# A change to a kernel

A Trainium2 kernel in Tile. Each change is traced through the code before it is run; then its result is given, and at the end why.

## The inputs

From the reference program:

~~~python
D_MODEL = 1024
BATCH = 1
SEQ = 256
DEPTH = 1
CHUNK = 64
D_MIX = 2 * D_MODEL
SSD_WIDTH = D_MIX // 2
SSD_HEAD_DIM = 64
SSD_HEADS = SSD_WIDTH // SSD_HEAD_DIM
SSD_GROUPS = 2
SSD_HPG = SSD_HEADS // SSD_GROUPS
SSD_STATE = 128
SSD_CONV = 4
SSD_CONV_CH = SSD_WIDTH + 2 * SSD_GROUPS * SSD_STATE
SC_WIDTH = D_MIX - SSD_WIDTH
SC_GROUP_DIM = 64
SC_GROUPS = SC_WIDTH // SC_GROUP_DIM
SC_CONV = 3
IN_COLS = SSD_WIDTH + SSD_CONV_CH + SSD_HEADS + 3 * SC_WIDTH
N_EXPERT_GROUPS = 4
EXPERTS_PER_GROUP = 8
N_EXPERTS = N_EXPERT_GROUPS * EXPERTS_PER_GROUP
TOP_K_IN_GROUP = 2
D_FF_EXPERT = D_MODEL // 2
EXPERT_BLOCK = 128
EPS = 1e-6
D_MIX_2 = D_MODEL
D_LRU = D_MIX_2 // 2
LRU_BLOCKS = 8
LRU_BLOCK = D_LRU // LRU_BLOCKS
CONV_WIDTH = 4
LRU_C = 8.0
GLA_HEADS = 4
GLA_DV = (D_MIX_2 - D_LRU) // GLA_HEADS
GLA_DK = GLA_DV // 2
GLA_K = GLA_HEADS * GLA_DK
GLA_V = GLA_HEADS * GLA_DV
GATE_RANK = 16
GATE_TAU = 16.0
D_FF = ((8 * D_MODEL // 3 + 255) // 256) * 256
def setup_inputs(seed=0):
    out = dict(first_inputs(seed))
    for name, value in second_inputs(seed + 1).items():
        if name != "x":
            out[name + "_2"] = value
    return out
def setup_inputs(seed=0):
    import zlib
    import numpy as np
    out = dict(_drawn_inputs(seed))
    spreads = {}
    factors = {'norm1_2': 2.931,
     'lru_ba_2': 42.729,
     'lru_bi_2': 33.63,
     'gla_b_alpha_2': 8.0,
     'gla_norm_2': 6.733,
     'norm2_2': 4.272,
     'final_norm_2': 7.755,
     'conv_b_2': 4.27}
    for name, (base, spread) in spreads.items():
        noise = np.random.default_rng([zlib.crc32(name.encode()), seed]).standard_normal(out[name].shape)
        drawn = base * np.exp(spread * noise) if base else spread * noise
        out[name] = __import__('jax').numpy.asarray(drawn.astype(out[name].dtype))
    for name, factor in factors.items():
        out[name] = (out[name] * factor).astype(out[name].dtype)
    return out
~~~

## The kernel

This version passes the check below. Parts that the changes do not touch are left out, as marked.

~~~python
from collections import deque
from contextlib import ExitStack
import concourse.bass as bass
import concourse.tile as tile
from concourse import mybir
from concourse._compat import with_exitstack
F32 = mybir.dt.float32
F32R = mybir.dt.float32r
I32 = mybir.dt.int32
BF16 = mybir.dt.bfloat16
AF = mybir.ActivationFunctionType
ALU = mybir.AluOpType
AX = mybir.AxisListType
PSUM = bass.MemoryType.PSUM
D = 1024
T = 256
NE = 32
CAP = 32
EPS = 1e-6
# ... lines 20 to 27 stand in the diff
EPOOL = ()
HTT = (250, 250, 251, 256)
NF = 22
MAGIC = float(0x5F3759DF)
LOG1P = (1.0, -0.4999990165233612, 0.3332996368408203, -0.24954134225845337, 0.1967593878507614,
# ... lines 33 to 43 left out
def kernel_body(ctx: ExitStack, tc: tile.TileContext, *aps, dbg=None, stage=9):
    nc = tc.nc
    A = dict(zip(_INS, aps))
    out = aps[len(_INS)]
    V, S, P, G = nc.vector, nc.scalar, nc.tensor, nc.gpsimd
    def dump(name, t):
        if dbg and name in dbg:
            nc.sync.dma_start(dbg[name], t)
    const = ctx.enter_context(tc.tile_pool(name="const", bufs=1, reuse_waits="tile"))
    ring = ctx.enter_context(tc.tile_pool(name="ring", bufs=RING))
# ... lines 54 to 60 stand in the diff
    h = big.tile([128, 2, D], F32, name="h")
    nc.sync.dma_start(h[:, 0, :], x_in[:, 0, :])
    nc.scalar.dma_start(h[:, 1, :], x_in[:, 1, :])
    iot = work.tile([128, 128], I32, name="iot")
    G.iota(iot, pattern=[[1, 128]], base=0, channel_multiplier=-1)
    ident = const.tile([128, 128], F32, name="ident")
    V.tensor_scalar(ident, iot, 0.0, None, op0=ALU.is_equal)
    identb = const.tile([128, 128], BF16, name="identb")
    V.tensor_scalar(identb, iot, 0.0, None, op0=ALU.is_equal)
    after = const.tile([128, 128], BF16, name="after")
    V.tensor_scalar(after, iot, 0.0, -1.0e30, op0=ALU.is_lt, op1=ALU.mult)
# ... lines 72 to 74 left out
    V.tensor_scalar(strict, iot, 0.0, None, op0=ALU.is_gt)
# ... lines 76 to 117 left out
            return ring.tile(shape, F32, name="raw", tag="raw")
# ... lines 119 to 147 left out
    G.iota(wfirst, pattern=[[-1, NE]], base=NE, channel_multiplier=0, allow_small_or_imprecise_dtypes=True)
    slots = const.tile([128, 128], F32, name="slots")
    G.iota(slots, pattern=[[1, 128]], base=-FAR, channel_multiplier=0, allow_small_or_imprecise_dtypes=True)
# ... lines 151 to 156 left out
    wa2 = const.tile([128, 4, 64], F32, name="wa2")
    wi2 = const.tile([128, 4, 64], F32, name="wi2")
# ... lines 159 to 182 left out
    def rsqrt_of(v, y, tmp, steps=3):
        V.tensor_scalar(tmp.bitcast(I32), v.bitcast(I32), 1, None, op0=ALU.logical_shift_right)
# ... lines 185 to 189 left out
    HALF = [(a, n, slice(n * 512, (n + 1) * 512)) for a in range(2) for n in range(2)]
    def rstd_chain(v, y, t):
        V.tensor_scalar(t.bitcast(I32), v.bitcast(I32), 1, None, op0=ALU.logical_shift_right)
# ... lines 193 to 199 left out
    def to_channels(src, tiles, hi, lo, quarters=((0, 0), (0, 1), (1, 0), (1, 1))):
# ... lines 201 to 211 left out
    def across_mm(dg, dst, p):
        P.matmul(p, ones, dg.rearrange("p a b -> p (a b)"), start=True, stop=True)
        S.activation(dst, p, AF.Copy)
# ... lines 215 to 218 left out
    def row_products(po, i, n, act, w, held, hold, order, done=None):
# ... lines 220 to 222 left out
        for a, j in order:
            ts, ns = slice(a * 128, (a + 1) * 128), slice(j * 512, (j + 1) * 512)
            for m, ((yh, yl), (wh, wl)) in enumerate(held):
                end = i == n - 1 and m == len(held) - 1
                P.matmul(po[a, j], yh[:, ts], wh[:, 0, ns], start=(i == 0), stop=False)
                P.matmul(po[a, j], yh[:, ts], wl[:, 0, ns], start=False, stop=False)
                P.matmul(po[a, j], yl[:, ts], wh[:, 0, ns], start=False, stop=end)
# ... lines 230 to 235 left out
        def tensor_tensor(self, *args, **kw):
            self.op = args, kw
# ... lines 238 to 240 left out
    def hilo(src, shape, bufs=4):
# ... lines 242 to 246 left out
        S.activation(hv, src, AF.Copy)
        lo_on[0].tensor_tensor(lv, src, hv.bitcast(F32), op=ALU.subtract)
        return hv, lv
    def stacked(dst, src, n):
        S.activation(dst[:n], src, AF.Copy)
        V.tensor_tensor(dst[32:32 + n], src, dst[:n].bitcast(F32), op=ALU.subtract)
# ... lines 253 to 257 left out
    cur = [0]
    def at(i, f, *args):
        due.setdefault(i, []).append((f, args))
    def later(n, f, *args):
        at(cur[0] + n, f, *args)
    pre = {}
    def at_pre(i, f, *args):
        pre.setdefault(i, []).append((f, args))
    def later_pre(n, f, *args):
        at_pre(cur[0] + n, f, *args)
    def run_units(units, ahead=2, ready=(), pool=lambda i: False):
        n = len(units)
        ready = list(ready)
        while len(ready) < min(ahead, n):
            ready.append(units[len(ready)][0]())
        prev = None
        for i in range(n):
            cur[0] = i
            lo_on[0] = G if pool(i + ahead) else V
            for f, args in pre.pop(i, []):
                f(*args)
            if len(ready) <= i + ahead < n:
                ready.append(units[i + ahead][0]())
            res = units[i][1](ready[i])
            ready[i] = None
            if prev:
                prev()
            for f, args in due.pop(i, []):
                f(*args)
            prev = (lambda f=units[i][2], r=res: f(r)) if units[i][2] else None
        lo_on[0] = V
        cur[0] = n
        if prev:
            prev()
        while due or pre:
            cur[0] = min([*due, *pre])
            for f, args in pre.pop(cur[0], []) + due.pop(cur[0], []):
                f(*args)
    def log1p_steps(u, acc):
        return [lambda: V.tensor_scalar(acc, u, LOG1P[-1], None, op0=ALU.mult)] + [
            lambda c=c: V.scalar_tensor_tensor(acc, acc, c, u, op0=ALU.add, op1=ALU.mult) for c in LOG1P[-2::-1]]
    def softplus_parts(x, dst, u):
        S.activation(u, x, AF.Abs)
        S.activation(u, u, AF.Exp, scale=-1.0)
        for f in log1p_steps(u, dst):
            f()
    def conv_taps(dst, o, w, n):
        S.activation(dst, o, AF.Copy, scale=w(n - 1))
# ... lines 306 to 308 left out
    wg, wu, wd = A["w_gate"][0], A["w_up"][0], A["w_down"][0]
    EW, EP = {}, {}
    eloads = deque([(0, "g"), (0, "u")])
    for e in range(1, NE):
# ... lines 313 to 318 stand in the diff
        src = (wg if m == "g" else wu)[e].rearrange("(k p) c -> p k c", p=128)
        for t, k0, n in parts:
            nc.sync.dma_start(t, src[:, k0:k0 + n, :])
            for i in range(0, n, 2):
                EP[e, (0 if m == "g" else 4) + (k0 + i) // 2] = t[:, i:i + 2, :]
    def load_expert():
        if eloads:
            e, m = eloads.popleft()
# ... lines 327 to 332 stand in the diff
                more_raw(None, 0)
        elif not (skip and skip.pop()):
            load_next2()
    wo2, wfi, wfo = A["w_out_2"][0], A["w_ffn_in_2"][0], A["w_ffn_out_2"][0]
    skip = [1, 1, 0, 0]
    R2 = {}
    loads2 = deque([("kq", 1024), ("lx", 0), ("v", 1536), ("lg", 512), ("g", 2048), (("wo", 0), 0), (("wo", 1), 0)])
    for c in range(11):
        loads2.append((("fi", c), 0))
# ... lines 342 to 344 left out
    def load_next2():
        if loads2:
            nm, c0 = loads2.popleft()
            if nm[0] == "wo":
                R2[nm] = raw_rows(wo2, 4 * nm[1])
            elif nm[0] == "fo":
                R2[nm] = raw_rows(wfo, 4 * nm[1], min(4, NF - 4 * nm[1]))
            elif nm[0] == "fi":
                t = R2[nm] = raw_tile([128, 8, 2, 256])
# ... lines 354 to 356 left out
            elif nm == "kq":
                t = R2[nm] = raw_tile([128, 8, 512])
                for c in (256, 0):
                    nc.sync.dma_start(t[:, :, c:c + 256], wcols("w_in_2", c0 + c, 256))
            else:
                R2[nm] = raw_cols("w_in_2", c0)
    def piece_split(e, j):
        src = EP[e, j] if (e, j) in EP else EW[e, "g" if j < 4 else "u"][:, 2 * (j % 4):2 * (j % 4) + 2, :]
        return hilo(src, (2, 512))
# ... lines 366 to 372 left out
    pend = deque([("bc", 2048), ("xs0", 1024), ("xs1", 1536),
                  ("c0", 3600), ("v0", 4624), ("b0", 2576), ("c1", 4112), ("v1", 5136), ("b1", 3088),
                  ("z0", 0), ("z1", 512), (2, None), (3, None), (0, None), (1, None)])
# ... lines 376 to 383 left out
    with ExitStack() as pp:
        psp = pp.enter_context(tc.tile_pool(name="psA0", bufs=1, space=PSUM, reuse_waits="tile"))
# ... lines 386 to 388 left out
        S.activation(small.tile([128, 1], F32, name="one"), ones[:, 0:1], AF.Sqrt)
        sq4, v, y = [small.tile([128, 2, 2], F32, name="sq4")] + [small.tile([128, 2], F32, name=n) for n in "vy"]
        for a, n, ns in HALF:
            if n:
                V.scalar_tensor_tensor(xn[:, a, ns], h[:, a, ns], 1.0, h[:, a, ns], op0=ALU.mult, op1=ALU.mult,
                                       accum_out=sq4[:, a, n:n + 1])
            else:
                S.activation(xn[:, a, ns], h[:, a, ns], AF.Square, accum_out=sq4[:, a, n:n + 1])
        V.tensor_tensor(v, sq4[:, :, 0], sq4[:, :, 1], op=ALU.add)
        V.tensor_scalar(v, v, 1.0 / D, EPS, op0=ALU.mult, op1=ALU.add)
        t = small.tile([128, 2], F32, name="t")
# ... lines 400 to 402 left out
        V.tensor_tensor(t, y, y, op=ALU.mult)
        V.tensor_tensor(t, t, v, op=ALU.mult)
        V.scalar_tensor_tensor(y, t, 1.5, y, op0=ALU.add, op1=ALU.mult)
        for a, n, ns in HALF:
            V.scalar_tensor_tensor(xn[:, a, ns], h[:, a, ns], y[:, a:a + 1], gmix[:, ns], op0=ALU.mult, op1=ALU.mult)
        keep_warm(psp, 9)
        early = []
        for i, q in enumerate(A_MAJOR):
            to_channels([xn[:, a, :] for a in range(2)],
                        lambda a, n: psp.tile([128, 4, 128], F32, name="tp", tag="tp", bufs=4), hnh, hnl, [q])
            if i in (0, 3):
                lo_on[0] = V if i else G
                early.append(hilo(R["bc"][:, :, len(early) * 128:len(early) * 128 + 128], (8, 128)))
    ps = psum_a.enter_context(tc.tile_pool(name="psA", bufs=1, space=PSUM, reuse_waits="tile"))
    sums = ps.tile([64, T], F32, name="sums")
    def col_unit(src, c0, after, m=128, tag="mm"):
        def sp():
            return hilo(src()[:, :, c0:c0 + m], (8, m))
        def mm(w):
            o = ps.tile([128, T], F32, name="mm", tag=tag, bufs={"mm": 3, "op": 2, "pp": 2}.get(tag, 1))
            for k in range(8):
                mm3(o[:m], w[0][:, k, :], w[1][:, k, :], hnh[:, k, :], hnl[:, k, :], k == 0, k == 7)
            return o
        return sp, mm, after
# ... lines 427 to 432 left out
    def narrow_unit(src, after, tag="mm"):
        def mm(w):
            o = ps.tile([128, T], F32, name="mm", tag=tag, bufs=3 if tag == "mm" else 1)
# ... lines 436 to 493 left out
    def after_xbc(dst, t):
        def f(o):
            acc = work.tile([128, T], F32, name="cacc", bufs=2)
# ... lines 497 to 624 left out
    def src(nm):
        return lambda: R[nm]
    gains = []
    units = [col_unit(src("bc"), t * 128, after_xbc(bc[:, t, :], 8 + t)) for t in range(4)]
# ... lines 629 to 657 left out
    def split_rows(m, g):
# ... lines 659 to 665 left out
        js = slice(4 * g, 4 * g + 4)
        src = (xs, sc)[m][:, js, :]
        S.activation(yhi[m][:, js, :], src, AF.Copy)
        V.tensor_tensor(ylo[m, g], src, yhi[m][:, js, :].bitcast(F32), op=ALU.subtract)
    held = []
    def add_rows(a, n):
        ns = slice(n * 512, (n + 1) * 512)
        V.tensor_tensor(h[:, a, ns], h[:, a, ns], po[a, n], op=ALU.add)
# ... lines 674 to 678 left out
    def route(a, n=None):
# ... lines 680 to 687 left out
        pt = ps.tile([128, 4, 128], F32, name="tp", tag=("mm", "tp", "mm", "yp")[2 * a + n], bufs=(3, 1, 3, 1)[2 * a + n])
# ... lines 689 to 693 left out
        else:
            S.activation(d, pt, AF.Copy)
    def row_unit(k, i):
        def sp():
            return hilo(R[k // 4][:, k % 4:k % 4 + 1, :], (1, D))
        def mm(w):
            if i == 0:
                for a, n, tag, bufs in ((0, 0, "acb", 2), (0, 1, "acb", 2), (1, 0, "yp", 1), (1, 1, "mm", 3)):
# ... lines 702 to 706 left out
        return sp, mm, None
    korder = list(range(8, 16)) + list(range(8))
    units += [row_unit(k, i) for i, k in enumerate(korder)]
    at(46, lambda: load_parts(*odd[0], [(work.tile([128, 4, 512], F32, name="rawx", tag="sc"), 0, 4)]))
    at(53, lambda: load_parts(*odd[0], [(work.tile([128, 2, 512], F32, name="rawx", tag="scc"), 4, 2),
                                        (big.tile([128, 2, 512], F32, name="rawx", tag="gain", bufs=2), 6, 2)]))
    first, early = early, []
    for j in range(2):
        at(len(units) - 3 + j, lambda j=j: early.append(piece_split(0, j)))
    at(48, lambda: S.activation(small.tile([128, 1], F32, name="one"), ones[:, 0:1], AF.Sqrt))
    run_units(units, ready=first)
    ss = small.tile([128, 2], F32, name="ss")
    L = [ROUTED[a] for a in range(2)]
    keep_warm(ps, WARM, "tp")
    pa.close()
    dump("h1", h)
# ... lines 723 to 725 left out
    def block2_consts():
        lam = cols2[:, c_lam:c_lam + 4]
        t1_, t2_ = [small.tile([128, 4], F32, name=f"lam{i}") for i in range(2)]
# ... lines 729 to 732 left out
        gains.append(gain_rows("final_norm", nc.gpsimd))
        V.tensor_tensor(gc, cols2[:, c_fn:c_fn + 8], cols2[:, c_n1:c_n1 + 8], op=ALU.mult)
    moe = ExitStack()
    mo = moe.enter_context(tc.tile_pool(name="mo", bufs=1, reuse_waits="tile"))
# ... lines 737 to 742 left out
    mx = mx_stack.enter_context(tc.tile_pool(name="mx", bufs=1, reuse_waits="tile"))
    mr_stack = ExitStack()
    more_raw(mr_stack.enter_context(tc.tile_pool(name="mr", bufs=1, reuse_waits="tile")), 2)
# ... lines 746 to 748 left out
    for a in range(2):
        G.tensor_tensor(xn[:, a, :], h[:, a, :], gains[0], op=ALU.mult)
    sq = mx.tile([128, D], F32, name="sq", tag="xse0")
    for a in range(2):
# ... lines 753 to 758 stand in the diff
    S.activation(small.tile([128, 1], F32, name="one"), ones[:, 0:1], AF.Exp)
    put_off = PutOff()
    lo_on[0] = put_off
    early.append(piece_split(0, 3))
    lo_on[0] = V
    def rstd():
        V.reciprocal(rs, t)
        G.tensor_tensor(t, rs, rs, op=ALU.mult)
        G.tensor_tensor(t, t, v, op=ALU.mult)
        G.tensor_scalar(t, t, -0.5, 1.5, op0=ALU.mult, op1=ALU.add)
        G.tensor_tensor(rs, rs, t, op=ALU.mult)
        for n in range(2):
            for a in range(2):
                x = xn[:, a, n * 512:(n + 1) * 512]
                S.activation(x, x, AF.Copy, scale=rs[:, a:a + 1])
# ... lines 774 to 817 left out
    V.tensor_tensor(d, m2, m1, op=ALU.subtract)
    for a in range(2):
        S.activation(ex[:, a, :], ex[:, a, :], AF.Exp, scale=rs[:, a:a + 1], accum_out=gw[:, a, :])
        S.activation(d[:, a, :], d[:, a, :], AF.Exp, scale=rs[:, a:a + 1])
    S.activation(small.tile([128, 1], F32, name="one"), ones[:, 0:1], AF.Silu)
# ... lines 823 to 828 left out
        V.tensor_scalar(g1, d, 1.0, None, op0=ALU.add)
        V.tensor_tensor(g1, g1, gw, op=ALU.mult)
        V.reciprocal(g1, g1)
        V.tensor_tensor(g2, g1, d, op=ALU.mult)
# ... lines 833 to 837 left out
    with ExitStack() as pp:
        OT, OG, CT = {}, {}, {}
        def slots_of(g):
            o = mx.tile([128, 2, 128], F32, name="oh", bufs=1)
# ... lines 842 to 845 left out
        def slots_back(g):
            o = mx.tile([128, 2, 128], F32, name="ohg", bufs=1)
# ... lines 848 to 851 left out
        def slots_turn(g):
# ... lines 853 to 855 left out
            c = mx.tile([128, 2, 128], F32R, name="ct")
            S.activation(c, p, AF.Copy)
# ... lines 858 to 860 left out
            gs = mx.tile([128, 1], F32, name="gs", bufs=2)
# ... lines 862 to 865 left out
        HS, SG = {}, {}
        def gather(g, hf):
            if g == 0:
                p = ps.tile([128, 4, 128], F32, name="gp", tag="mm", bufs=3)
# ... lines 870 to 876 left out
            ks = slice(4 * hf, 4 * hf + 4)
            if hf == 0:
                XS[g] = mx.tile([128, 8, 256], F32R, name="xse", tag=f"xse{g % 2}")
            xv = XS[g][:, ks, :].rearrange("p k (e q) -> p k e q", q=64)
            src = p.rearrange("p k (e c) -> p k e c", e=4)
            S.activation(xv[:, :, :, 0:32], src, AF.Copy)
            V.tensor_tensor(xv[:, :, :, 32:64], src, xv[:, :, :, 0:32].bitcast(F32), op=ALU.subtract)
        P1, PY = {}, {}
        def piece(e, j):
            x0 = 64 * (e % 4)
            def mm(w):
# ... lines 888 to 896 left out
            return (lambda: piece_split(e, j)), mm, None
        def evac(e, i):
            t = mx.tile([64, 512], F32, name=f"p1s{i}")
            S.activation(t, P1[e, i], AF.Copy)
            P1[e, i] = t
        def turn(e, i):
            if i == 0:
                HS[e] = ps.tile([128, 4, 64], F32, name="p2", tag="p2")
            p = HS[e]
            t = P1.pop((e, i))
            for f in range(4):
                P.matmul(p[:, f, 32 * i:32 * i + 32], t[:, f * 128:(f + 1) * 128], fold, start=True, stop=True)
            if i == 0:
# ... lines 910 to 916 stand in the diff
                PY[e // 4] = [ps.tile([128, 512], F32, name=f"py{n}") for n in range(2)]
            r = slice(32 * (e % 4), 32 * (e % 4) + 32)
            for n in range(2):
                P.matmul(PY[e // 4][n][r], HS[e][:, f, :], EW[e, "d"][:, f, n * 512:(n + 1) * 512],
# ... lines 921 to 924 left out
        def y_out(g):
# ... lines 926 to 929 left out
            for c in range(0, D, w):
                ns, y = slice(c, c + w), PY[g][c // 512][:, c % 512:c % 512 + w]
                S.activation(yh[:, ns], y, AF.Copy, scale=gs)
                V.scalar_tensor_tensor(yl[:, ns], y, gs, yh[:, ns].bitcast(F32), op0=ALU.mult, op1=ALU.subtract)
            ysb[g] = yh, yl
        def combine(g, a, n, tag=("pc", 2)):
            p = ps.tile([128, 512], F32, name="pc", tag=tag[0], bufs=tag[1])
            ns = slice(n * 512, (n + 1) * 512)
            for i in range(2):
                P.matmul(p, CT[g][0][:, a, :], ysb[g][i][:, ns], start=(i == 0), stop=(i == 1))
            V.tensor_tensor(h[:, a, ns], h[:, a, ns], p, op=ALU.add)
        def overflow():
            mr_stack.close()
            over = nc.values_load(cmax[0:1, 0:1], min_val=0, max_val=T)
            with tc.If(over > CAP), ExitStack() as ov:
                op_ = ov.enter_context(tc.tile_pool(name="ov", bufs=1))
                ow = ov.enter_context(tc.tile_pool(name="ow", bufs=2))
                def block(e, base):
# ... lines 948 to 957 left out
                    for hf in range(2):
# ... lines 959 to 964 left out
                        ks = slice(4 * hf, 4 * hf + 4)
# ... lines 966 to 977 left out
                    sg = op_.tile([128, 512], F32, name="osg")
                    S.activation(sg, pgu[0], AF.Silu)
                    V.tensor_tensor(sg, sg, pgu[1], op=ALU.mult)
                    p = ps.tile([128, 4, 128], F32, name="gp", tag="gp")
                    for f in range(4):
                        P.transpose(p[:, f, :], sg[:, f * 128:(f + 1) * 128], ident)
# ... lines 984 to 991 left out
                    for n in range(2):
                        ns = slice(n * 512, (n + 1) * 512)
                        wt = ow.tile([128, 4, 512], F32, name="owt")
                        nc.sync.dma_start(wt, wd[bass.ds(e, 1), :, ns].rearrange("o (k p) c -> p (o k) c", p=128))
# ... lines 996 to 998 left out
                        V.tensor_copy(y[:, ns], p)
                    for a in range(2):
                        for n in range(2):
                            ns = slice(n * 512, (n + 1) * 512)
                            p = ps.tile([128, 512], F32, name="oyp", tag="pc", bufs=2)
                            P.matmul(p, ct[:, a, :], y[:, ns], start=True, stop=True)
                            V.tensor_tensor(h[:, a, ns], h[:, a, ns], p, op=ALU.add)
# ... lines 1006 to 1011 left out
        X2, early2 = {}, []
        def pools2():
            hn = ctx.enter_context(tc.tile_pool(name="hn", bufs=1, side="right", reuse_waits="tile"))
            X2["pool"] = ExitStack()
            xc = X2["pool"].enter_context(tc.tile_pool(name="xc", bufs=1, side="right", reuse_waits="tile"))
            X2["hi"], X2["lo"] = [hn.tile([128, 8, T], F32R, name=f"hn{i}") for i in "hl"]
            X2["g"] = xc.tile([128, 2, D], F32, name="g2")
            X2["x"] = xc.tile([128, 512], F32, name="junk2")
            X2["sh"], X2["sg"] = [small.tile([128, 2, 2], F32, name=f"s{i}") for i in "hg"]
# ... lines 1021 to 1030 left out
        def last_turned(g):
            c = CT[g][0].rearrange("p a t -> p (a t)")
            hi, lo = X2["hi"], X2["lo"]
            for q in (0, 2):
# ... lines 1035 to 1040 left out
                for k in (2 * q, 2 * q + 2, 2 * q + 1, 2 * q + 3):
                    p = HT[k // 2][:, k % 2, :]
                    S.activation(hi[:, k, :], p, AF.Copy, scale=gc[:, k:k + 1])
                    V.scalar_tensor_tensor(lo[:, k, :], p, gc[:, k:k + 1], hi[:, k, :].bitcast(F32),
                                           op0=ALU.mult, op1=ALU.subtract)
# ... lines 1046 to 1057 stand in the diff
                early2.append(hilo(R2["kq"][:, :, c:c + 128], (8, 128)) if early2 else narrow(wz2))
        gather(0, 0)
        gather(0, 1)
        psum_a.close()
        ps = pp.enter_context(tc.tile_pool(name="psE", bufs=1, space=PSUM, reuse_waits="tile"))
# ... lines 1063 to 1073 left out
        for e in range(NE):
# ... lines 1075 to 1081 left out
            g = e // 4
            if e % 4 == 3:
                at(b + 8, y_out, g)
                if e == NE - 1:
# ... lines 1086 to 1093 stand in the diff
        at(249, overflow)
        at(250, pools2)
        for i, t in enumerate(HTT):
            at(t, h_turned, i)
        at(257, split2, 1)
        run_units([piece(e, j) for e in range(NE) for j in range(8)], ready=early, pool=lambda i: i in EPOOL)
    mx_stack.close()
    moe.close()
    dump("h2", h)
    if stage == 2:
        X2["pool"].close()
        return
    with ExitStack() as pc:
        hnh, hnl = X2["hi"], X2["lo"]
        gains += [gain_rows("norm2_2", nc.gpsimd), gain_rows("final_norm_2", nc.gpsimd)]
        mix = ExitStack()
        mw = mix.enter_context(tc.tile_pool(name="mw", bufs=1, reuse_waits="tile"))
        rsb = mw.tile([128, T], F32, name="rsb")
        v4, y4, t4 = [small.tile([128, 4], F32, name=f"w{i}") for i in range(3)]
        v1, v2, y1, y2, t2 = v4[:, 0:2], v4[:, 2:4], y4[:, 0:2], y4[:, 2:4], t4[:, 0:2]
        dg = mw.tile([128, 2, 128], F32, name="dg", tag="sq2", bufs=2)
        def scales2():
            V.tensor_tensor(v1, X2["sh"][:, :, 0], X2["sh"][:, :, 1], op=ALU.add)
            V.tensor_tensor(v2, X2["sg"][:, :, 0], X2["sg"][:, :, 1], op=ALU.add)
            V.tensor_scalar(v1, v1, 1.0 / D, EPS, op0=ALU.mult, op1=ALU.add)
            V.tensor_scalar(t2, v1, EPS, None, op0=ALU.mult)
# ... lines 1120 to 1148 stand in the diff
            nonlocal al, s2, vt
            X2["pool"].close()
            mw2 = mix.enter_context(tc.tile_pool(name="mw2", bufs=1, side="right", reuse_waits="tile"))
            al, s2, vt = [mw2.tile([128, 4, T], F32, name=n, tag=n) for n in ("al", "s2", "vt")]
            vt = vt.rearrange("p (a c) t -> p a (c t)", a=2)
            X2["mw2"] = mw2
        def after_lx(t):
            def f(o):
                def w(j):
                    return cols2[:, c_cw2 + 4 * j + t:c_cw2 + 4 * j + t + 1]
                a = xf[:, t, :]
                x = rg[:, t, :]
                V.tensor_tensor(x, o, rsb, op=ALU.mult)
                def first():
                    S.activation(a, x, AF.Identity, scale=w(3), bias=cols2[:, c_cb2 + t:c_cb2 + t + 1])
                def rest():
                    for j in (2, 1, 0):
                        s = 3 - j
                        V.scalar_tensor_tensor(a[:, s:], x[:, :T - s], w(j), a[:, s:], op0=ALU.mult, op1=ALU.add)
                later(1, first)
                later(1, rest)
                later_pre(2, gate_mm, t)
                if t == 3:
                    load_next2()
            return f
        def gate_mm(t):
            p = ps.tile([128, 2, T], F32, name="tp", tag="tq")
            for i in range(2):
                P.matmul(p[:, i, :], wab[i][:, t, :], xf[:, t, :], start=True, stop=True)
            later(0, gate_act, t, p)
        def gate_act(t, p):
            for i, (dst, c) in enumerate(((rg, c_ba), (ix, c_bi))):
                S.activation(dst[:, t, :], p[:, i, :], AF.Sigmoid, bias=cols2[:, c + t:c + t + 1])
            G.tensor_tensor(ix[:, t, :], ix[:, t, :], xf[:, t, :], op=ALU.mult)
        def lru_exp(t):
            S.activation(al[:, t, :], rg[:, t, :], AF.Exp, scale=sp8[:, 4 + t:5 + t])
            S.activation(rg[:, t, :], rg[:, t, :], AF.Tanh, scale=sp8[:, t:t + 1])
            if t == 3:
                G.tensor_tensor(s2, al, al, op=ALU.mult)
        def lru_q():
            V.scalar_tensor_tensor(s2, s2, 1.0, rg, op0=ALU.add, op1=ALU.mult)
        def lru_u():
            S.activation(s2, s2, AF.Sqrt)
            G.tensor_tensor(s2, s2, ix, op=ALU.mult)
# ... lines 1193 to 1195 left out
        def after_lg(t):
            def f(o):
                nonlocal gl
                if t == 0:
                    gl = X2["mw2"].tile([128, 4, T], F32, name="gl", tag="gl")
                V.tensor_tensor(gl[:, t, :], o, rsb, op=ALU.mult)
# ... lines 1202 to 1206 left out
        def lru_out(t):
            if t == 0:
                act["lh"], act["ll"] = [X2["mw2"].tile([128, 4, T], F32R, name="l" + n, tag=n) for n in ("al", "s2")]
            V.tensor_tensor(gl[:, t, :], gl[:, t, :], rg[:, t, :], op=ALU.mult)
            S.activation(act["lh"][:, t, :], gl[:, t, :], AF.Copy)
        def lru_lo(t):
            V.tensor_tensor(act["ll"][:, t, :], gl[:, t, :], act["lh"][:, t, :].bitcast(F32), op=ALU.subtract)
        zs = mw.tile([16, T], F32, name="zs", tag="zs")
        zb, zu, za, kd, qs, qd = [mw.tile([128, 2, T], F32, name=n, tag=n) for n in ("zb", "zu", "za", "kd", "qs", "qd")]
        eb = mw.tile([128, 2, 4], F32, name="eb")
# ... lines 1217 to 1225 stand in the diff
            for j in range(2):
                P.matmul(p[:, j, :], wal[:, j * 128:(j + 1) * 128], zs, start=True, stop=True)
            later(0, zexp)
        def zexp():
            for j in range(2):
                V.tensor_scalar(zb[:, j, :], Z["p"][:, j, :], cols2[:, c_gb + j:c_gb + j + 1], None, op0=ALU.add)
            S.activation(zu, zb, AF.Abs)
            S.activation(zu, zu, AF.Exp, scale=-1.0)
            poly = log1p_steps(zu, za)
            def steps(n):
# ... lines 1236 to 1245 stand in the diff
                V.tensor_tensor_scan(zu[:, j, :], cmask, zb[:, j, :], 0.0, op0=ALU.mult, op1=ALU.add)
            bv = zu.rearrange(c4, c=4)
            be = bv[:, :, :, 63:64]
            V.tensor_tensor(za.rearrange(c4, c=4), be.to_broadcast([128, 2, 4, 64]), bv, op=ALU.subtract)
            later(2, lambda: [S.activation(za, za, AF.Exp, scale=1.0 / 16),
                              S.activation(eb.unsqueeze(3), be, AF.Exp, scale=1.0 / 16)])
            later(2, kq_decay)
        def kq_decay():
            V.tensor_tensor(kd, kd, za, op=ALU.mult)
            V.tensor_tensor(qd.rearrange(c4, c=4), qs.rearrange(c4, c=4),
                            eb.unsqueeze(3).to_broadcast([128, 2, 4, 64]), op=ALU.mult)
        def after_k(j):
            return lambda o: V.tensor_tensor(kd[:, j, :], o, rsb, op=ALU.mult)
        def after_q(j):
            def f(o):
                V.scalar_tensor_tensor(qs[:, j, :], o, 0.125, rsb, op0=ALU.mult, op1=ALU.mult)
                if j == 1:
                    load_next2()
            return f
        def k_turn():
# ... lines 1266 to 1270 left out
            later(0, V.tensor_copy, Z["kdt"], p)
        def v_unit(i):
            def sp():
                return hilo(R2["v"][:, 2 * i:2 * i + 2, :], (2, 512))
            def mm(w):
                if i == 0:
                    Z["v"] = [ps.tile([128, 512], F32, name="op", tag="op", bufs=2) for _ in range(2)]
                for a in range(2):
                    ts = slice(a * 128, (a + 1) * 128)
# ... lines 1280 to 1284 left out
            def af(_):
                for a in range(2):
                    S.activation(vt[:, a, :], Z["v"][a], AF.Copy, scale=y2[:, a:a + 1])
                load_next2()
            return sp, mm, af if i == 3 else None
        st = [None] + [mw.tile([128, 2, 128], F32, name=f"st{c}") for c in range(1, 4)]
        sT = {}
        def update(c):
            r = slice((c % 2) * 64, (c % 2) * 64 + 64)
# ... lines 1294 to 1305 left out
            later(0, fin)
        def scores(a):
            sT[a] = mw.tile([128, 4, 128], F32, name="sT", tag=("zu", "za")[a])
            ts = slice(a * 128, (a + 1) * 128)
            for s in range(2):
                p = ps.tile([128, 2, 128], F32, name="sc", tag=("tq", "ss")[s])
                r = slice(s * 64, s * 64 + 64)
                for j in range(2):
                    P.matmul(p[:, j, :], kd[r, j, ts], qs[r, j, ts], start=True, stop=True)
                later(0, lambda p=p, s=s: V.tensor_tensor(sT[a][:, s::2, :], p,
                                                          diag[:, None, :].to_broadcast([128, 2, 128]), op=ALU.mult))
        def after_g(hd):
            def f(o):
                if hd % 2 == 0:
                    Z["sg", hd // 2] = mw.tile([128, 2, T], F32, name="sg", tag=("wab0", "wab1")[hd // 2])
                V.tensor_tensor(Z["sg", hd // 2][:, hd % 2, :], o, rsb, op=ALU.mult)
# ... lines 1322 to 1324 left out
        def g_silu():
            for i in range(2):
                S.activation(Z["sg", i], Z["sg", i], AF.Silu)
        def og_gate():
            for i in range(2):
                o = Z["og", i]
                G.tensor_tensor(o, o, Z["sg", i], op=ALU.mult)
        def attend(hd):
# ... lines 1333 to 1344 left out
            def evac():
                S.activation(sq, p, AF.Square)
# ... lines 1347 to 1351 left out
            later(0, evac)
            later_pre(1, sums_)
        n3 = [mw.tile([128, 2, 4], F32, name=f"n{i}") for i in range(3)]
        def gla_norm0():
            Z["nv"] = mw.tile([4, T], F32, name="nv", tag="zs")
            S.activation(Z["nv"], Z["ss"], AF.Copy, scale=1.0 / 128)
            Z["nr"] = mw.tile([64, T], F32R, name="nr", tag="cmask")
            G.memset(Z["nr"].bitcast(F32), 0.0)
        def gla_norm1():
# ... lines 1361 to 1367 left out
            G.tensor_scalar(v, v, -0.5, None, op0=ALU.mult)
            for _ in range(3):
                G.tensor_tensor(t, y, y, op=ALU.mult)
                G.tensor_tensor(t, t, v, op=ALU.mult)
                G.tensor_scalar(t, t, 1.5, None, op0=ALU.add)
                G.tensor_tensor(y, y, t, op=ALU.mult)
# ... lines 1374 to 1383 left out
        def gla_split(i):
# ... lines 1385 to 1389 left out
            lo = mw.tile([128, 2, T], F32R, name="gl_", tag=("zu", "za")[i])
            S.activation(hi, o, AF.Copy)
# ... lines 1392 to 1394 left out
        def rows_mm(k, n_k, act_, w, tags, hold, order, done):
            if k == 0:
                for i, (a, n, _) in enumerate(HALF):
                    po[a, n] = ps.tile([128, 512], F32, name="po", tag=tags[i], bufs=3 if tags[i] == "mm" else 2)
            row_products(po, k, n_k, act_, w, held, hold, order, done)
        TURN3 = {(0, 1): [(0, 0)], (1, 1): [(1, 0), (0, 1), (1, 1)]}
        def mixed(a, n):
            ns = slice(n * 512, (n + 1) * 512)
            if not x3:
                x3.extend(X2["mw2"].tile([128, D], F32, name="x3", tag=t) for t in ("gl", "vt"))
            V.tensor_tensor(h[:, a, ns], h[:, a, ns], po[a, n], op=ALU.add)
            (V if a else G).tensor_tensor(x3[a][:, ns], h[:, a, ns], gains[2][:, ns], op=ALU.mult)
            for b in TURN3.get((a, n), ()):
                to_channels(x3, lambda a, n: ps.tile([128, 4, 128], F32, name="tp", tag=("tp", "tq", "ss", "mm")[2 * a + n],
                                                     bufs=(1, 1, 1, 3)[2 * a + n]), hnh, hnl, [b])
        x3 = []
        def row_unit2(k):
            def mm(w):
# ... lines 1413 to 1416 left out
                rows_mm(k, 8, (hi, lo), w, ("op", "op", "mm", "mm"), 2, N_MAJOR, mixed)
                if k % 4 == 3:
                    load_next2()
            return (lambda: hilo(R2["wo", k // 4][:, k % 4:k % 4 + 1, :], (1, D))), mm, None
        def src2(nm):
            return lambda: R2[nm]
        def from_scale(f):
# ... lines 1424 to 1437 stand in the diff
        for hd in range(4):
            at_pre(17 + hd // 2, attend, hd)
        at(19, gla_norm0)
        at_pre(20, gla_norm1)
        at_pre(22, gla_norm2)
        at(21, g_silu)
        at(22, og_gate)
        for i in range(2):
            at_pre(23 + i, gla_scale, i)
# ... lines 1447 to 1449 left out
        at(16, lru_q)
        at(17, lru_u)
        for t in range(4):
            at(18 + t // 2, lru_scan, t)
# ... lines 1454 to 1468 stand in the diff
        late = pc.enter_context(tc.tile_pool(name="late", bufs=1, reuse_waits="tile"))
        xn = late.tile([128, 2, D], F32, name="xn3")
        rsb = late.tile([128, T], F32, name="rsb3")
        dg = late.tile([128, 2, 128], F32, name="dg3")
        junk = late.tile([128, 512], F32, name="junk")
        def squares():
            for a, n, ns in HALF:
                S.activation(junk, h[:, a, ns], AF.Square, accum_out=X2["sh"][:, a, n:n + 1])
        def mean_rstd():
            V.tensor_tensor(v1, X2["sh"][:, :, 0], X2["sh"][:, :, 1], op=ALU.add)
            V.tensor_scalar(v1, v1, 1.0 / D, EPS, op0=ALU.mult, op1=ALU.add)
            rstd_chain(v1, y1, t2)
        squares()
# ... lines 1482 to 1487 stand in the diff
                    V.tensor_tensor(t, o, rsb, op=ALU.mult)
                    def silu():
# ... lines 1490 to 1500 stand in the diff
                    t = sgf.pop(f)
                    V.tensor_tensor(t, t, o, op=ALU.mult)
                    later(1, act_split, f, t)
                return col_unit(lambda: R2["fi", f // 2][:, :, 1, :], (f % 2) * 128, after, tag="pp" if f == 1 else "mm")
            def act_split(f, t):
                hi = late.tile([128, T], F32R, name="ah", bufs=5)
                lo = late.tile([128, T], F32R, name="al", bufs=5)
                S.activation(hi, t, AF.Copy)
# ... lines 1509 to 1511 left out
            fs = [[small.tile([128, 1], F32, name=f"f{a}{i}") for i in range(4)] for a in range(2)]
            def final(a, n):
                ns = slice(n * 512, (n + 1) * 512)
                x, (s0, s1, v, y) = xn[:, a, :], fs[a]
                V.tensor_tensor(h[:, a, ns], h[:, a, ns], po[a, n], op=ALU.add)
                S.activation(junk, h[:, a, ns], AF.Square, accum_out=(s0, s1)[n])
                (V if a and n else G).tensor_tensor(x[:, ns], h[:, a, ns], gains[3][:, ns], op=ALU.mult)
                if n:
# ... lines 1520 to 1523 left out
                    S.activation(x[:, 0:512], x[:, 0:512], AF.Copy, scale=y)
# ... lines 1525 to 1527 left out
            def out_unit(f):
                def mm(w):
# ... lines 1530 to 1532 left out
                return (lambda: hilo(R2["fo", f // 4][:, f % 4:f % 4 + 1, :], (1, D))), mm, None
            units = []
            for f in range(NF):
                units += [gate_unit(f), up_unit(f)]
                if f >= 3:
# ... lines 1538 to 1544 stand in the diff
        'w_down', 'final_norm', 'norm1_2', 'w_in_2', 'conv_w_2', 'conv_b_2', 'lru_wa_2', 'lru_ba_2',
        'lru_wi_2', 'lru_bi_2', 'lru_lambda_2', 'gla_w_alpha_2', 'gla_b_alpha_2', 'gla_norm_2', 'w_out_2',
        'norm2_2', 'w_ffn_in_2', 'w_ffn_out_2', 'final_norm_2']
_OUTS = [((1, 256, 1024), 'float32')]
def kernel(**inputs):
# ... lines 1550 to 1556 left out
    for name in _INS:
        a = _np.ascontiguousarray(inputs[name])
        arrays[f"in_{name}_dram"] = a
        args.append(nc.dram_tensor(f"in_{name}_dram", a.shape, _mybir.dt.from_np(a.dtype), kind="ExternalInput").ap())
    for i, (shape, dtype) in enumerate(_OUTS):
        dt = _mybir.dt.from_np(_np.dtype(dtype))
        args.append(nc.dram_tensor(f"out_{i}_dram", shape, dt, kind="ExternalOutput").ap())
# ... lines 1564 to 1567 left out
~~~

## The check

Each version is built for the chip and then run in the instruction-level simulator with its race detector on. The run must end, and the outputs must be finite and agree with the reference within bounds. A version can fail by a data race, a semaphore race, a deadlock, NaN or inf, wrong values, a read of memory that it has not written, or a refusal by the build. The simulator fills memory that was never written with NaN and refuses most reads of bytes that still belong to an earlier tile. Tile gives a tile its slot at its first write; tiles of one tag take their slots in the order in which the code first writes them, while other ready work may be reordered; a deadlock over slots is found when the kernel is built. The race detector takes semaphore waits and drains, with what follows from them, as order. Queue order serves between TensorE's matmuls and transposes, except in the row-tile case below; on another engine it does not order a compute instruction's write after an earlier compute instruction's read, whatever the distance. It also counts as data races, when nothing orders them, two engines on one PSUM bank and 32-partition quadrant, reads included; two matmuls from different row tiles of one tiling mode into one bank and quadrant; and two Pool instructions in which different Q7 cores both read or both write the same 16 partitions, the cores being counted from each operand's start partition. A wait on an engine's compute instruction covers its earlier compute instructions. Most reads of SBUF or PSUM bytes last written under another tensor's name are refused, padding included.

## Change 1, to the kernel above

~~~diff
--- before.py
+++ after.py
@@ -20,8 +20,12 @@
 RING = 5
 FAR = 1000
 RSTD = 5
-WARM = 20
+WARM = 17
+STEPS = (5, 5)
+P2 = (4, 5, 6, 7, 8, 9, 10, 11, 12)
+KT = 13
 LATE = 1
+PART = 6
 LEAD = 5
 DOWN0 = (3, 4, 5, 6)
 WARM2 = 4
@@ -54,7 +58,7 @@
     split = ctx.enter_context(tc.tile_pool(name="split", bufs=1, reuse_waits="tile"))
     big = ctx.enter_context(tc.tile_pool(name="big", bufs=1, reuse_waits="tile"))
     ctx.enter_context(tc.manual_schedule())
-    small = ctx.enter_context(tc.tile_pool(name="small", bufs=2))
+    small = ctx.enter_context(tc.tile_pool(name="small", bufs=1))
     pa = ctx.enter_context(ExitStack())
     work = pa.enter_context(tc.tile_pool(name="pa", bufs=1, reuse_waits="tile"))
     x_in = A["x"].rearrange("o (a p) d -> p (o a) d", p=128)
@@ -313,6 +317,7 @@
         eloads += [(e, "g"), (e, "u"), (e - 1, "d")] if e <= LATE else [(e, "g"), (e - 1, "d"), (e, "u")]
     eloads.append((NE - 1, "d"))
     odd = [(0, "g"), (2, "u")]
+    part = (PART, "g")
     for t in odd:
         eloads.remove(t)
     def load_parts(e, m, parts):
@@ -327,6 +332,9 @@
             t = EW[e, m] = raw_tile([128, 4, D] if m == "d" else [128, 8, 512])
             src = {"g": wg, "u": wu, "d": wd}[m][e].rearrange("(k p) c -> p k c", p=128)
             n = (4 if m == "d" else 8) // (4 if e == NE - 1 else 1)
+            if (e, m) == part:
+                nc.sync.dma_start(t[:, 2:, :], src[:, 2:, :])
+                return
             for k in range(0, t.shape[1], n):
                 nc.sync.dma_start(t[:, k:k + n, :], src[:, k:k + n, :])
             if not eloads:
@@ -753,6 +761,7 @@
         S.activation(sq, h[:, a, :], AF.Square, accum_out=ss[:, a:a + 1])
     load_parts(*odd[1], [(mx.tile([128, 4, 512], F32, name="rawx", tag="xse1"), 0, 4)] +
                [(big.tile([128, 2, 512], F32, name="rawx", tag="gain", bufs=2), k, 2) for k in (4, 6)])
+    load_parts(*part, [(mx.tile([128, 2, 512], F32, name="rawq"), 0, 2)])
     v, rs, t = [small.tile([128, 2], F32, name=n) for n in "vyt"]
     G.tensor_scalar(v, ss, 1.0 / D, EPS, op0=ALU.mult, op1=ALU.add)
     S.activation(t, v, AF.Sqrt)
@@ -910,7 +919,7 @@
                 SG[e] = mx.tile([128, 4, 32], F32, name="sg", bufs=1)
                 S.activation(SG[e], p[:, :, 0:32], AF.Silu)
             else:
-                HS[e] = mx.tile([128, 4, 32], F32, name="hs", bufs=2)
+                HS[e] = mx.tile([128, 4, 32], F32, name="hs", bufs=1)
                 V.tensor_tensor(HS[e], SG.pop(e), p[:, :, 32:64], op=ALU.mult)
         def down(e, f):
             if e % 4 == 0 and f == 0:
@@ -1046,12 +1055,11 @@
         def last_rows(g):
             for (a, n, ns), tag in zip(HALF, (("p2", 1), ("py0", 1), ("py1", 1), ("gp", 1))):
                 combine(g, a, n, tag)
+                if not a:
+                    G.tensor_tensor(X2["g"][:, a, ns], h[:, a, ns], gains[1][:, ns], op=ALU.mult)
+            split2(1)
             for a, n, ns in HALF:
-                (V if a else G).tensor_tensor(X2["g"][:, a, ns], h[:, a, ns], gains[1][:, ns], op=ALU.mult)
-        def squares2():
-            for src, acc in ((h, X2["sh"]), (X2["g"], X2["sg"])):
-                for a, n, ns in HALF:
-                    S.activation(X2["x"], src[:, a, ns], AF.Square, accum_out=acc[:, a, n:n + 1])
+                S.activation(X2["x"], h[:, a, ns], AF.Square, accum_out=X2["sh"][:, a, n:n + 1])
         def split2(n):
             for _ in range(n):
                 c = 128 + 128 * len(early2)
@@ -1086,8 +1094,6 @@
                     at(b + 9, last_turned, g)
                     at(b + 9, split2, 1)
                     at(b + 9, last_rows, g)
-                    at(b + 9, split2, 1)
-                    at(b + 9, squares2)
                     continue
                 for a, n, _ in HALF:
                     at(b + 9 + a, combine, g, a, n)
@@ -1120,29 +1126,39 @@
             V.scalar_tensor_tensor(v2, v2, 1.0 / D, t2, op0=ALU.mult, op1=ALU.add)
             rsqrt_of(v4, y4, t4)
             across(y2, dg)
-        def rows2_():
-            for a in range(2):
-                S.activation(h[:, a, :], X2["g"][:, a, :], AF.Copy, scale=y1[:, a:a + 1])
-            dump("x2", h)
+        def rows2_(a):
+            S.activation(h[:, a, :], X2["g"][:, a, :], AF.Copy, scale=y1[:, a:a + 1])
+            if a:
+                dump("x2", h)
+                more_bufs()
+        def gains2():
+            for n in range(2):
+                ns = slice(n * 512, (n + 1) * 512)
+                V.tensor_tensor(X2["g"][:, 1, ns], h[:, 1, ns], gains[1][:, ns], op=ALU.mult)
+        def squares2():
+            for a, n, ns in HALF:
+                S.activation(X2["x"], X2["g"][:, a, ns], AF.Square, accum_out=X2["sg"][:, a, n:n + 1])
         psm = ExitStack()
         ps = psm.enter_context(tc.tile_pool(name="psC", bufs=1, space=PSUM, reuse_waits="tile"))
         def buf(name, tag=None, dt=F32):
             return mw.tile([128, 4, T], dt, name=name, tag=tag or name)
-        SCALE = 4
+        SCALE = 5
         wab = [mw.tile([128, 4, 128], F32, name=f"wab{i}", tag=f"wab{i}") for i in range(2)]
         diag = mw.tile([128, 128], F32, name="diag")
         cmask = mw.tile([128, T], F32, name="cmask")
-        def masks():
-            for t, src_ in zip(wab, (wa2, wi2)):
+        def blanks():
+            for t in wab:
                 G.memset(t, 0.0)
-                for s in range(2):
-                    r = slice(s * 64, (s + 1) * 64)
-                    G.tensor_copy(t[r, :, r], src_[r])
             G.memset(diag, 0.0)
             for s in range(2):
                 G.memset(diag[s * 64:(s + 1) * 64, s * 64:(s + 1) * 64], 1.0)
             G.memset(cmask, 1.0)
             G.memset(cmask.rearrange("p (c t) -> p c t", c=4)[:, :, 0:1], 0.0)
+        def blocks():
+            for t, src_ in zip(wab, (wa2, wi2)):
+                for s in range(2):
+                    r = slice(s * 64, (s + 1) * 64)
+                    V.tensor_copy(t[r, :, r], src_[r])
         xf, rg, ix = [buf(n) for n in ("xf", "rg", "ix")]
         al = s2 = gl = vt = None
         def more_bufs():
@@ -1217,9 +1233,10 @@
         c4 = "p j (c t) -> p j c t"
         Z = {}
         def after_z(o):
-            S.activation(zs, o[32:48], AF.Copy)
-            V.tensor_tensor(zs, zs, o[:16], op=ALU.add)
-            V.tensor_tensor(zs, zs, rsb[:16], op=ALU.mult)
+            z1 = za[:16, 0, :]
+            V.tensor_tensor(z1, o[32:48], rsb[32:48], op=ALU.mult)
+            V.tensor_tensor(zs, o[:16], rsb[:16], op=ALU.mult)
+            V.tensor_tensor(zs, zs, z1, op=ALU.add)
             later_pre(1, zf)
         def zf():
             Z["p"] = p = ps.tile([128, 2, T], F32, name="tp", tag="tp")
@@ -1236,10 +1253,10 @@
                 for _ in range(n):
                     poly.pop(0)()
                 if poly:
-                    later(1, steps, 2)
+                    later(1, steps, STEPS[1])
                 else:
                     later(1, la)
-            later(1, steps, 4)
+            later(1, steps, STEPS[0])
         def la():
             V.scalar_tensor_tensor(zb, zb, 0.0, za, op0=ALU.min, op1=ALU.subtract)
             for j in range(2):
@@ -1424,14 +1441,15 @@
             return lambda o: at(SCALE, f, o)
         units = [narrow_unit(lambda: wz2, from_scale(after_z), tag="ss")]
         units += [col_unit(src2("kq"), 256 + j * 128, from_scale(after_k(j))) for j in range(2)]
-        units += [col_unit(src2("kq"), j * 128, after_q(j), tag=("mm", "op")[j]) for j in range(2)]
-        units += [col_unit(src2("lx"), t * 128, after_lx(t)) for t in range(4)]
+        units += [col_unit(src2("kq"), j * 128, (after_q(j), from_scale(after_q(j)))[j < SCALE - 4], tag=("mm", "op")[j])
+                  for j in range(2)]
+        units += [col_unit(src2("lx"), t * 128, after_lx(t), tag="mm" if t else "op") for t in range(4)]
         units += [v_unit(i) for i in range(4)]
         units += [col_unit(src2("lg"), t * 128, after_lg(t)) for t in range(4)]
         units += [col_unit(src2("g"), t * 128, after_g(t)) for t in range(4)]
         units += [row_unit2(i) for i in range(8)]
-        at_pre(13, k_turn)
-        at_pre(13, scores, 0)
+        at_pre(KT, k_turn)
+        at_pre(KT, scores, 0)
         at_pre(14, scores, 1)
         for c in range(3):
             at_pre(14 + c, update, c)
@@ -1454,15 +1472,18 @@
             at(19 + t // 2, lru_out, t)
             at(20 + t // 2, lru_lo, t)
         at(18, lru_gelu)
-        at(1, scales2)
+        at(0, blanks)
+        at(0, gains2)
+        at(2, squares2)
+        at(2, scales2)
         at_pre(SCALE, lambda: across_mm(dg, rsb, ps.tile([128, T], F32, name="rsp", tag="tq")))
-        at(SCALE, rows2_)
-        at(5, more_bufs)
-        at(3, masks)
+        at(6, blocks)
+        for a in range(2):
+            at(6 + a, rows2_, a)
         early3 = []
         for j in range(2):
             at(len(units) - 2 + j, lambda j=j: early3.append(hilo(R2["fi", 0][:, :, j, 0:128], (8, 128))))
-        run_units(units, ready=early2, pool=lambda i: i in (4, 6, 7, 8, 9, 10, 11, 12))
+        run_units(units, ready=early2, pool=lambda i: i in P2)
         psm.close()
         mix.close()
         dump("x3", h)
@@ -1482,6 +1503,7 @@
         with ExitStack() as pp:
             ps = pp.enter_context(tc.tile_pool(name="psF", bufs=1, space=PSUM, reuse_waits="tile"))
             sgf, actf = {}, {}
+            SCALE3 = 4
             def gate_unit(f):
                 def after(o):
                     t = sgf[f] = late.tile([128, T], F32, name="sgf", bufs=3)
@@ -1490,11 +1512,11 @@
                         S.activation(t, t, AF.Silu)
                         G.tensor_tensor(t, t, rsb, op=ALU.mult)
                     (later(1, silu) if f else silu())
-                return col_unit(lambda: R2["fi", f // 2][:, :, 0, :], (f % 2) * 128, after if f > 1 else lambda o: at(SCALE, after, o),
+                return col_unit(lambda: R2["fi", f // 2][:, :, 0, :], (f % 2) * 128, after if f > 1 else lambda o: at(SCALE3, after, o),
                                 tag="pp" if f == 2 else "mm")
             def up_unit(f):
                 def after(o):
-                    at(max(cur[0] + 1, SCALE + 1 + f), gated, o)
+                    at(max(cur[0] + 1, SCALE3 + 1 + f), gated, o)
                     if f % 2 == 1:
                         load_next2()
                 def gated(o):
@@ -1538,7 +1560,7 @@
                     units.append(out_unit(f - 3))
             units += [out_unit(NF - 3), out_unit(NF - 2), out_unit(NF - 1)]
             at(1, lambda: [mean_rstd(), across(y1, dg)])
-            at_pre(SCALE, lambda: across_mm(dg, rsb, ps.tile([128, T], F32, name="rsp", tag="rsp")))
+            at_pre(SCALE3, lambda: across_mm(dg, rsb, ps.tile([128, T], F32, name="rsp", tag="rsp")))
             run_units(units, ready=early3, pool=lambda i: i in (3, 4))
 _INS = ['x', 'norm_mix', 'w_in', 'ssd_conv_w', 'ssd_conv_b', 'dt_bias', 'a_log', 'd_skip', 'ssd_norm',
         'sc_conv_w', 'sc_norm', 'w_out', 'norm_ffn', 'w_router_group', 'w_router_expert', 'w_gate', 'w_up',
~~~

### Trace

1. The hunks, in order.
- Constants: `WARM` 17; `STEPS`, `P2`, `KT`, `PART` are new.
- Pool `small` goes from two buffers to one.
- `part = (6, "g")`: `load_expert` fills only `t[:, 2:, :]`, and `load_parts` fills k 0–1 into `rawq` in `mx` (4 KiB).
- `hs` goes to one buffer.
- `last_rows` does half 0 of `X2["g"]` and the squares of `h`; half 1 moves to `gains2`, and the squares of `X2["g"]` move to the mixer's `squares2`.
- `rows2_` takes `a` and calls `more_bufs` at a=1.
- `masks` splits into `blanks` (Pool) and `blocks` (VectorE).
- `SCALE` becomes 5; the last phase gets `SCALE3 = 4`.
- `after_z` uses `za[:16, 0, :]` as scratch.
- q0 is deferred by `from_scale`; lx0 takes tag "op".
- The event table is renumbered.

2. Expert 6 gate. `load_parts(*part, [(…, 0, 2)])` has k0=0 and n=2, so one trip sets `EP[6, 0] = t[:, 0:2, :]`. `piece_split(6, 0)` finds that key. For j=1 it reads `EW[6,"g"][:, 2:4, :]`, and j=3 reads 6:8, all inside `t[:, 2:, :]`. Is ring row 0:2 ever read? In the printed code only piece_split slices it, and EP takes precedence. The early `return` skips `if not eloads`, but (6,"g") is not last in the deque, so nothing is lost.

3. `small` with one buffer. Visible repeats are "one" (only written) and "v", "y", "t". The first v, y, t are last used in the `xn` scaling before `to_channels`; the second set is written after the router's squares. No printed use of the first set follows. The other visible names (`sq4`, `lam0`, `lam1`, `w0`–`w2`, `f00`…, `sh`, `sg`, `ss`) are single. Tiles in left-out lines cannot be checked.

4. `hs` with one buffer. `turn(e,1)` writes it and `down(e,f)` reads it. The event offsets are in lines left out. Experts come every 8 steps, so one buffer holds if all four downs of e precede `turn(e+1,1)`. `y_out` at `b + 8` follows the downs of its group. The offsets themselves stay unseen.

5. Space: +4 KiB in `mx` against 512 B from `hs` and half of `small`. The total cannot be formed.

6. `split2` count. Before: two at `b + 9` and one at 257. After: one at `b + 9`, one inside `last_rows`, one at 257. `early2` still gets narrow z, c=256 and c=384, matching units 0, 1, 2.

7. Does moving the read of `gains[1]` into `gains2` clash with `gain_rows("norm2_2")` and `gain_rows("final_norm_2")`, emitted before it? The allocation inside `gain_rows` is left out. Suppose it is tag "gain" with two slots: `gains[3]`'s DMA, on the Pool queue, would wait for `gains2`'s VectorE read, which comes later in the code. For a cycle, that read would have to need Pool work behind the DMA. At i=0 three units are ready, so no split is issued; the matmul runs on TensorE; `blanks` is on Pool, and `gains2` reads only `h` and `gains[1]`. VectorE reaches it without Pool. Does the builder accept a slot freed by a later line? The passing code needs this: `load_parts(*odd[1], …)` takes both "gain" slots, while `EP[0,3]`, held in a "gain" tile, is split afterwards by `piece_split(0, 3)`. No cycle results.

8. Squares and scales. At step 2 the list order is `squares2`, then `scales2`. `X2["g"][:,0]` comes from Pool in `last_rows` and `[:,1]` from VectorE at step 0; `sh` comes from `last_rows`. All four columns of `sg` are written before `scales2` adds them. `across(y2, dg)` precedes `across_mm` in pre(5), which writes `rsb`.

9. PSUM through the first trips. Unit 0 takes "ss"; units 1, 2, 3 take the three "mm" slots; unit 4 "op"; unit 5 (lx0) the second "op". The afters of units 0–3 are queued at 5: unit 3's after runs at i=4, and `j < SCALE - 4` is 0 < 1, so it is deferred. Unit 4's after runs at i=5 as `prev()`, after pre(5) has written `rsb`. Unit 6 needs "mm" at i=6, after due(5) has issued the reads that free it. v_unit 0 at i=9 needs two "op" slots; lx0 was read at i=6. With lx0 in "mm", unit 5 at i=5 would have had to wait for a slot that the reads due at 5 free; the new tag avoids that.

10. `after_z`. The product has PSUM `o[32:48]` and SBUF `rsb[32:48]`, both from partition 32, with output from partition 0; only one input is in PSUM. The sum has `zs` and `z1`, both from partition 0. `za` is next written by the first log1p step at 7, after `z1` has been consumed. Tile orders these.

11. Does `STEPS` fit the polynomial? `poly.pop(0)` has no guard, so the length must be a multiple of 5. The old 4, 2, 2… wanted an even length; the old la had to leave `kq_decay` before pre(13): length 10 gives la at 10 and decay at 12, while 12 would put decay at 13, too late. Hence the length is at most 10. LOG1P's tail is left out; the printed coefficients, within 1e-6 of -1/2, suit ten terms better than eight. With ten: `zexp` 6, steps 7 and 8, la 9, decay 11, `k_turn` pre(13).

12. Masks. `blanks` at 0 zeroes `wab`; `blocks` at 6 copies on VectorE at partitions 0 and 64, source and destination alike. `gate_mm(0)` is in pre(8), as after_lx(0) runs at 6. `diag` and `cmask` are complete at 0 and first used at 13 and 9.

13. `rows2_` at 6 and 7 overwrites `h` after `gains2` and the squares have read it. At a=1 `more_bufs` closes `xc` after its last reader has been issued. `vt` is first written at i=13, `al` later still; neither is None then.

14. `SCALE3` is assigned before its lambdas run, and value 4 keeps the last phase's timing. Dropping three `keep_warm` trips removes only dummy work on the printed face of it.

15. Weighing. No fault follows from the printed lines. The riskiest new access is `gains2` reading `gains[1]` after later gain loads are issued; it closes because the read sits on VectorE with no Pool predecessor behind that DMA. Residual risks are hidden `small` tiles or `hs` offsets giving a slot deadlock, space, and the length of LOG1P. The forecast is that the version should pass.

Verdict before the run: it passes the check (chance of passing: 77 in 100).

### Result

The version passed the check.

## Why change 1 passed

A near version deadlocked:

~~~text
DeadlockException: Deadlock detected!
Tile raw_8147 (needed by I-8148, InstDMACopy from kernel.py::364) is waiting for a slot of tag 'raw' (without tag= or offset=, a tile's tag is its name) of pool 'ring' (bufs=5); all of that tag's slots are held by raw_7467, raw_7539, raw_7644, raw_7837, raw_7969.
Tile sgf_7942 (needed by I-7943, InstTensorTensor from kernel.py::1509) is waiting for a slot of tag 'sgf' (without tag= or offset=, a tile's tag is its name) of pool 'late' (bufs=3); all of that tag's slots are held by sgf_7871, sgf_7873, sgf_7877.
If the tiles on a line above must be live at the same time, raise bufs= for their tag or give some of them another tag.
[cut]
~~~

From that version to this one:

~~~diff
--- before.py
+++ after.py
@@ -1504,4 +1504,5 @@
             ps = pp.enter_context(tc.tile_pool(name="psF", bufs=1, space=PSUM, reuse_waits="tile"))
             sgf, actf = {}, {}
+            SCALE3 = 4
             def gate_unit(f):
                 def after(o):
@@ -1512,9 +1513,9 @@
                         G.tensor_tensor(t, t, rsb, op=ALU.mult)
                     (later(1, silu) if f else silu())
-                return col_unit(lambda: R2["fi", f // 2][:, :, 0, :], (f % 2) * 128, after if f > 1 else lambda o: at(SCALE, after, o),
+                return col_unit(lambda: R2["fi", f // 2][:, :, 0, :], (f % 2) * 128, after if f > 1 else lambda o: at(SCALE3, after, o),
                                 tag="pp" if f == 2 else "mm")
             def up_unit(f):
                 def after(o):
-                    at(max(cur[0] + 1, SCALE + 1 + f), gated, o)
+                    at(max(cur[0] + 1, SCALE3 + 1 + f), gated, o)
                     if f % 2 == 1:
                         load_next2()
@@ -1560,5 +1561,5 @@
             units += [out_unit(NF - 3), out_unit(NF - 2), out_unit(NF - 1)]
             at(1, lambda: [mean_rstd(), across(y1, dg)])
-            at_pre(SCALE, lambda: across_mm(dg, rsb, ps.tile([128, T], F32, name="rsp", tag="rsp")))
+            at_pre(SCALE3, lambda: across_mm(dg, rsb, ps.tile([128, T], F32, name="rsp", tag="rsp")))
             run_units(units, ready=early3, pool=lambda i: i in (3, 4))
 _INS = ['x', 'norm_mix', 'w_in', 'ssd_conv_w', 'ssd_conv_b', 'dt_bias', 'a_log', 'd_skip', 'ssd_norm',
~~~

The easiest break was the last phase. Change 1 sets `SCALE = 5`, and that phase shared the name until `SCALE3 = 4`.

`sgf` has `bufs=3`. Units 0 to 7 are g0, u0, g1, u1, g2, u2, g3, u3, and g3's `after` runs as `prev()` at i=7, before the events due at 7.

With 4, sgf0 and sgf1 are written at 4 and sgf2 at 5. `gated(0)` runs at 5 and `act_split(0)` at 6, so the last printed read of sgf0 stands ahead of sgf3's write.

With 5, sgf2 is written first at 5, then sgf0 and sgf1. `gated(0)` moves to 6 and `act_split(0)` to 7, behind sgf3's write. All three slots are then held, and no printed last read stands before the fourth first write.

The message says this: `sgf_7942`, needed by an InstTensorTensor, waits for slots held by three `sgf` tiles. The rule comes from the message and code: a fourth tile of a three-slot tag needs an earlier tile whose last read does not wait behind the fourth's first write. A later line on another engine can serve, as step 7 found. That the blocking read is the left-out low-part operation on VectorE is likely. The `raw` line is likely a consequence. The earlier kernel was protected by its own `SCALE = 4`.

On a chip. No chip run of this version is shown, and a pass in the simulator leaves that open.

The trace in hindsight. Step 14 decided it: "value 4 keeps the last phase's timing" names the protecting line, but the three `sgf` slots were not counted, nor what 5 would do there. Step 9's recount holds: with lx0 in "mm", unit 5 at i=5 would have to wait for a slot that the afters due at 5 free. Step 11's ten terms rest on the left-out tail of `LOG1P`. Step 7 supposes the left-out `gain_rows` allocation, and steps 3 and 4 lean on unseen `small` tiles and `down` offsets. The pass settles those doubts, and space, for the build and simulator only.

To carry over. When a shared schedule constant is raised for one phase, recount every other phase that reads it: for each rotating tag, check that an earlier tile's last read does not wait behind the first write that needs its slot.
